# A change to a kernel

A Trainium2 kernel in raw Bass. Each change is traced through the code before it is run; then its result is given, and at the end why.

## The inputs

From the reference program:

~~~python
D_MODEL = 2048
BATCH = 1
SEQ = 256
DEPTH = 1
S5_WIDTH = D_MODEL // 2
S5_GROUP = 16
S5_GROUPS = S5_WIDTH // S5_GROUP
S5_STATE = 64
S5_DT_MIN = 0.001
S5_DT_MAX = 0.1
DN_HEADS = 8
DN_DK = 128
DN_DV = 128
DN_QK_WIDTH = DN_HEADS * DN_DK
DN_V_WIDTH = DN_HEADS * DN_DV
DN_CONV = 4
DN_CHUNK = 64
DN_DT_MIN = 0.001
DN_DT_MAX = 0.1
FFN_DIM = 5632
FFN_CONV = 3
NORM_EPS = 1e-6
OFF_U = S5_WIDTH
OFF_QKV = OFF_U + 2 * DN_QK_WIDTH + DN_V_WIDTH
OFF_Z = OFF_QKV + DN_V_WIDTH
OFF_BETA = OFF_Z + DN_HEADS
OFF_ALPHA = OFF_BETA + DN_HEADS
OFF_GS = OFF_ALPHA + D_MODEL
N_IN = OFF_GS + D_MODEL
SPLITS = [OFF_U, OFF_QKV, OFF_Z, OFF_BETA, OFF_ALPHA, OFF_GS]
GRID_W = 64
CTX_LEN = 256
D_MIX = D_MODEL
D_ATTN = D_MIX // 2
D_RWKV = D_MIX - D_ATTN
HEAD_DIM = 64
N_HEADS_A = D_ATTN // HEAD_DIM
N_KV_HEADS = 4
GQA_GROUP = N_HEADS_A // N_KV_HEADS
WINDOW = 128
BLOCK = 128
BAND = BLOCK + 2 * WINDOW
ROPE_BASE = 10000.0
RWKV_HEAD = 64
N_HEADS_R = D_RWKV // RWKV_HEAD
def setup_inputs(seed=0):
    out = dict(first_inputs(seed))
    for name, value in second_inputs(seed + 1).items():
        if name != "x":
            out[name + "_2"] = value
    return out
def setup_inputs(seed=0):
    import zlib
    import numpy as np
    out = dict(_drawn_inputs(seed))
    spreads = {}
    factors = {'mix_norm_w': 4.271,
     's5_log_dt': 38.352,
     's5_a_re': 64.0,
     's5_a_im': 38.128,
     's5_b_re': 52.584,
     's5_b_im': 54.912,
     's5_c_re': 53.32,
     's5_c_im': 53.736,
     'dn_norm_w': 8.0,
     'ffn_norm_w': 3.855,
     'final_norm_w': 2.742,
     'ada_b_2': 2.781,
     'norm1_g_2': 5.249,
     'norm2_g_2': 26.113,
     'attn_sink_2': 8.0,
     'w_up_2': 13.557,
     'k_k_2': 200.0,
     'k_a_2': 5.173,
     'lnx_g_2': 172.43,
     'lnx_b_2': 200.0,
     'w0_2': 3.664}
    for name, (base, spread) in spreads.items():
        noise = np.random.default_rng([zlib.crc32(name.encode()), seed]).standard_normal(out[name].shape)
        drawn = base * np.exp(spread * noise) if base else spread * noise
        out[name] = jnp.asarray(drawn.astype(out[name].dtype))
    for name, factor in factors.items():
        out[name] = (out[name] * factor).astype(out[name].dtype)
    return out
~~~

## The kernel

This version passes the check below. Parts that the changes do not touch are left out, as marked.

~~~python
import concourse.bass as bass
from concourse import mybir
from contextlib import ExitStack
import numpy as np
F32 = mybir.dt.float32
F32R = mybir.dt.float32r
U32 = mybir.dt.uint32
ALU = mybir.AluOpType
ACT = mybir.ActivationFunctionType
AX = mybir.AxisListType
ds = bass.ds
P = 128
# ... lines 13 to 30 left out
class Steps:
    def __init__(self, sem, names):
        self.sem, self.names, self.k = sem, names, 0
    def did(self, name):
        assert self.names[self.k % len(self.names)] == name, (self.names[self.k % len(self.names)], name)
        self.k += 1
        return self.sem
    def at(self, i, name):
        return self.sem, i * len(self.names) + (self.names.index(name) + 1)
    def before(self, i, bodies=1):
        return self.sem, i * (bodies * len(self.names))
# ... lines 42 to 55 left out
PARAMS = [("mix_norm", 16), ("ffn_norm", 16), ("final_norm", 16), ("a_re", 32), ("a_im", 32),
          ("log_dt", 32), ("s5_d", 8), ("conv", 96), ("dn_norm", 1), ("a_log", 1), ("dt_bias", 1),
          ("ffn_conv", 264), ("ada_b", 96), ("norm1", 16), ("norm2", 16), ("final2", 16),
          ("sink", 16), ("ts_prev", 28), ("ts_next", 28), ("w0", 16), ("a0", 16), ("k_k", 8),
# ... lines 60 to 65 left out
def program(nc, d):
    ctx = ExitStack()
    with ctx:
# ... lines 69 to 71 left out
        def sem(name):
            return ctx.enter_context(nc.semaphore(name))
        def steps(name, names):
            return Steps(sem(name), names.split())
# ... lines 76 to 160 left out
        par_in = sem("par_in")
        settled = sem("settled")
        x_in, x_back = sem("x_in"), sem("x_back")
        landed = [sem(f"landed{n}") for n in range(4)]
        hi_ready, lo_ready, used = sem("hi_ready"), sem("lo_ready"), sem("used")
        free = [sem(f"free{n}") for n in range(4)]
        out_done = sem("out_done")
        na = steps("na", "sq0 sq1 sq2 sq3 sqrt")
        nv = steps("nv", "var rec h0 h1 h2 h")
        np_ = steps("np_", "sum")
        sa = steps("split_act", "hi0 hi1 hi2 hi3")
        sv = steps("split_dve", "lo0 lo1 lo2 lo3")
        ab_in, ab_done, ab_read = sem("ab_in"), sem("ab_done"), sem("ab_read")
        conv_read = sem("conv_read")
        dv = sem("dve_chain")
# ... lines 176 to 196 left out
        def products(pe, rnd, k, tiles, bank, act_hi, act_lo, first, last, turn=None):
# ... lines 198 to 237 left out
        def norm_pe(pe, n):
# ... lines 239 to 242 left out
            mm.then_inc(np_.did("sum"), 1)
        def norm_dve(dve, n, w, out, x=x):
            dve.wait_ge(*np_.at(n, "sum"))
# ... lines 246 to 275 left out
        def freed(phase, i, per, o, r_off=0):
# ... lines 277 to 280 left out
        def settle(eng):
            eng.sem_inc(settled, 1)
# ... lines 283 to 287 left out
        ada_landed = [sem("ada_landed0"), sem("ada_landed1")]
        ada_used, ada_copied, ada_cols, ada_read = sem("ada_used"), sem("ada_copied"), sem("ada_cols"), sem("ada_read")
        cv_in, ada_zero, ada_sel_set = sem("cv_in"), sem("ada_zero"), sem("ada_sel_set")
        cva = steps("cva", "silu")
        q_names = " ".join
        s5_in, s5_ct_in = [sem("s5_in0"), sem("s5_in1")], [sem("s5_ct_in0"), sem("s5_ct_in1")]
        io_in, mask_in = sem("io_in"), sem("mask_in")
        s5ca = steps("s5_coef_act", "dt mag sin half")
        s5cv = steps("s5_coef_dve", "p1 p2 done")
        s5t = steps("s5_turns", "f0 f1 f2")
        s5g = steps("s5_trig", "sp sn hs sq cos")
        s5v = steps("s5_v", "c0 c1 c2 c3 v0 v1 v2 zr zi x0 x1 x2")
        s5_bu, s5_read, s5_sum, s5_gelu = sem("s5_bu"), sem("s5_read"), sem("s5_sum"), sem("s5_gelu")
        gate_done = sem("gate_done")
        una, unp = steps("unit_act", q_names([f"sq{p}" for p in range(8)] + ["sqrt"])), \
            steps("unit_pe", q_names([f"sum{p}" for p in range(8)] + [f"bc{p}" for p in range(8)]))
        unv = steps("unit_dve", q_names(["zero one hot s0 s1 eps rec"] + [f"mul{p}" for p in range(8)]))
        rwa = steps("rows_act", "beta exp ln ea egc kdec cols")
        rwv = steps("rows_dve", "neg g gc kdec")
        rwp = steps("rows_pe", "cols")
        dna = steps("dn_a", q_names(["e1 bv"] + [f"vn{c}" for c in range(NCH)] + ["sq o"]))
        dnv = steps("dn_v", q_names(["df kb el qg kg kd em at aqm aq init"]
                                    + [f"ur{c} st{c}" for c in range(NCH)] + ["var"]))
        dnp = steps("dn_p", q_names(["eg be gc kt kk kq vt"] + [f"ks{c} vn{c} o{c} st{c}" for c in range(NCH)] + ["sum"]))
        dn_wide = sem("dn_wide")
        dnta, dntv = steps("dn_tail_a", "sqrt"), steps("dn_tail_v", "rec o1 o2")
        inv = [(sem(f"inv_pe{a}"), sem(f"inv_dve{a}"), tuple(v[:, 2 * a:2 * a + 2, :] for v in (i_a, i_t, i_tt, i_p)),
                pa[2 * a:2 * a + 2], "tt") for a in range(2)]
        branch_done = sem("branch_done")
        glu_v = steps("glu_v", "out")
        mrg_v, mrg_a, mrg_lo = steps("mrg_v", "sum"), sem("mrg_hi"), sem("mrg_lo")
        branch_lo, ones_set = sem("branch_lo"), sem("ones_set")
        conv_sum = sem("conv_sum")
        CONV0 = 72
        ff_silu, ff_prod, ff_hi, ff_lo = sem("ff_silu"), sem("ff_prod"), sem("ff_hi"), sem("ff_lo")
# ... lines 323 to 628 left out
        def unit_act(act):
            for p in range(8):
                act.wait_ge(conv_read, 16)
                if p >= 2:
                    act.wait_ge(*unp.at(0, f"sum{p - 2}"))
# ... lines 634 to 641 left out
        def unit_pe(pe):
            yield
            for p in range(8):
# ... lines 645 to 652 left out
                mm.then_inc(unp.did(f"sum{p}"), 1)
# ... lines 654 to 669 left out
        def unit_dve(dve):
# ... lines 671 to 676 left out
            dve.tensor_reduce(n_s[S], ident[S, 0:8], AX.X, ALU.add).then_inc(unv.did("s0"), 1)
            dve.wait_ge(*unv.at(0, "s0"))
            dve.tensor_scalar(n_s[S], n_s[S], float(P) - 1.0, 1.0, ALU.mult, ALU.add).then_inc(unv.did("s1"), 1)
# ... lines 680 to 684 left out
            dve.wait_ge(*unv.at(0, "s1"))
# ... lines 686 to 760 left out
            return mm
        def as_wide(bank, like):
            n = like.shape[1]
            return bank[:, 0:n * P].rearrange("p (m s) -> p m s", m=n)
        def over(ap, like):
            return ap.broadcast_to([P, like.shape[1], P])
        def invert_pe(pe, n, sets):
            for l in range(1, 5):
                for by_pe, by_dve, (i_a, i_t, i_tt, i_p), b, want in sets:
                    pe.wait_ge(by_dve, n * 17 + (3 if l == 1 else 3 * l - 1))
                    each_of(pe, b[0], i_a, i_t).then_inc(by_pe, 1)
                yield
                for by_pe, by_dve, (i_a, i_t, i_tt, i_p), b, want in sets:
                    pe.wait_ge(by_dve, n * 17 + 3 * l + 1)
                    each_of(pe, b[1], i_tt, i_p).then_inc(by_pe, 1)
                yield
            for by_pe, by_dve, (i_a, i_t, i_tt, i_p), b, want in sets:
                pe.wait_ge(by_dve, n * 17 + 14)
                each_of(pe, b[0], i_a, i_t).then_inc(by_pe, 1)
            yield
            for by_pe, by_dve, (i_a, i_t, i_tt, i_p), b, want in sets:
                pe.wait_ge(by_dve, n * 17 + 16)
                (each_of(pe, b[1], i_tt, i_p) if want == "t" else each_of(pe, b[1], i_p, i_tt)).then_inc(by_pe, 1)
            yield
        def invert_dve(dve, n, sets, masks):
            for by_pe, by_dve, (i_a, i_t, i_tt, i_p), b, want in sets:
                dve.tensor_tensor(i_tt, i_a, over(masks[:, 0:1, :], i_p), ALU.mult).then_inc(by_dve, 1)
            for by_pe, by_dve, (i_a, i_t, i_tt, i_p), b, want in sets:
                dve.wait_ge(by_dve, n * 17 + 1)
                dve.tensor_tensor(i_tt, i_tt, over(ident[:].unsqueeze(1), i_p), ALU.add).then_inc(by_dve, 1)
            for by_pe, by_dve, (i_a, i_t, i_tt, i_p), b, want in sets:
                dve.wait_ge(by_dve, n * 17 + 2)
                dve.transpose(i_t, i_tt).then_inc(by_dve, 1)
            yield
            for l in range(1, 5):
                for by_pe, by_dve, (i_a, i_t, i_tt, i_p), b, want in sets:
                    dve.wait_ge(by_pe, n * 10 + 2 * l - 1)
                    dve.tensor_tensor(i_p, as_wide(b[0], i_p), over(masks[:, l:l + 1, :], i_p), ALU.mult).then_inc(by_dve, 1)
                yield
                for by_pe, by_dve, (i_a, i_t, i_tt, i_p), b, want in sets:
                    dve.wait_ge(by_pe, n * 10 + 2 * l)
                    dve.tensor_tensor(i_t, as_wide(b[1], i_p), i_t, ALU.add).then_inc(by_dve, 1)
                for by_pe, by_dve, (i_a, i_t, i_tt, i_p), b, want in sets:
                    dve.wait_ge(by_dve, n * 17 + 3 * l + 2)
                    dve.transpose(i_tt, i_t).then_inc(by_dve, 1)
                yield
            for by_pe, by_dve, (i_a, i_t, i_tt, i_p), b, want in sets:
                dve.wait_ge(by_pe, n * 10 + 9)
                dve.tensor_tensor(i_p, as_wide(b[0], i_p), over(masks[:, 5:6, :], i_p), ALU.mult).then_inc(by_dve, 1)
            yield
            for by_pe, by_dve, (i_a, i_t, i_tt, i_p), b, want in sets:
                dve.wait_ge(by_pe, n * 10 + 10)
                out = i_t if want == "t" else i_tt
                dve.tensor_tensor(out, as_wide(b[1], i_p), out, ALU.add).then_inc(by_dve, 1)
            yield
        def lower(ap, b, first=0):
            return ap.rearrange("p m (k s) -> p m k s", s=2 * b)[:, :, :, first:first + b]
        def packed(ap, b):
            return ap[:, :, 0:C // 2].rearrange("p m (k s) -> p m k s", s=b)
        def narrow(bank, first=0):
            return bank[:, first:first + 4 * C].rearrange("p (m s) -> p m s", m=4)
        def all4(mask):
# ... lines 823 to 831 stand in the diff
                        r = half(e ^ swap)
                        w = rhs[e][r, m, :]
                        o = outs[e][r, m * C:m * C + C]
# ... lines 835 to 842 stand in the diff
            for by_pe, by_dve, (i_a, i_t, i_tt, i_p), b, want in sets:
                pe.wait_ge(by_dve, n * 17 + (3 * l if l == 1 else 3 * l - 1))
            blocks_pe(pe, n, sets, 2 * l - 1, [s[3][0] for s in sets], [s[2][0] for s in sets], [s[2][1] for s in sets])
        def inv_sum_pe(pe, n, sets, l):
            for by_pe, by_dve, (i_a, i_t, i_tt, i_p), b, want in sets:
                pe.wait_ge(by_dve, n * 17 + (3 * l + 1))
            lhs = [i_p if l == 5 and want == "tt" else i_tt for _, _, (i_a, i_t, i_tt, i_p), b, want in sets]
            rhs = [i_tt if l == 5 and want == "tt" else i_p[:, :, 0:C // 2] for _, _, (i_a, i_t, i_tt, i_p), b, want in sets]
            blocks_pe(pe, n, sets, 2 * l, [s[3][1] for s in sets], lhs, rhs)
        def inv_first_dve(dve, n, sets):
            for by_pe, by_dve, (i_a, i_t, i_tt, i_p), b, want in sets:
                dve.tensor_tensor(i_tt, i_a, all4(0), ALU.mult).then_inc(by_dve, 1)
            for by_pe, by_dve, (i_a, i_t, i_tt, i_p), b, want in sets:
                dve.wait_ge(by_dve, n * 17 + 1)
                dve.tensor_tensor(i_tt, i_tt, all4(10), ALU.add).then_inc(by_dve, 1)
            for by_pe, by_dve, (i_a, i_t, i_tt, i_p), b, want in sets:
                dve.wait_ge(by_dve, n * 17 + 2)
                dve.transpose(i_t, i_tt).then_inc(by_dve, 1)
        def inv_mask_dve(dve, n, sets, l):
            w = 2 ** l
            for by_pe, by_dve, (i_a, i_t, i_tt, i_p), b, want in sets:
                dve.wait_ge(by_pe, n * 10 + (2 * l - 1))
                m = all4(l)
                if l == 5 and want == "tt":
                    dve.tensor_tensor(i_p, narrow(b[0]), m, ALU.mult).then_inc(by_dve, 1)
                else:
                    dve.tensor_tensor(packed(i_p, w), lower(narrow(b[0]), w), lower(m, w), ALU.mult)\
                       .then_inc(by_dve, 1)
        def inv_sum_dve(dve, n, sets, l):
            w = 2 ** l
            for by_pe, by_dve, (i_a, i_t, i_tt, i_p), b, want in sets:
                dve.wait_ge(by_pe, n * 10 + 2 * l)
                if l == 5 and want == "tt":
                    out = lower(i_tt, w, w)
                    dve.tensor_tensor(out, lower(narrow(b[1]), w, w), out, ALU.add).then_inc(by_dve, 1)
                else:
                    out = lower(i_t, w)
                    dve.tensor_tensor(out, packed(narrow(b[1]), w), out, ALU.add).then_inc(by_dve, 1)
            if l < 5:
                for by_pe, by_dve, (i_a, i_t, i_tt, i_p), b, want in sets:
                    dve.wait_ge(by_dve, n * 17 + (3 * l + 2))
                    dve.transpose(i_tt, i_t).then_inc(by_dve, 1)
        def tok(c):
            return c // 2, slice(C * (c % 2), C * (c % 2) + C)
        DN_TURNS = 27
        DN_SPAN = 4 * DN_TURNS
        DN_ADA = {}
        for _b in range(ADA_DN):
            _t = _b * DN_SPAN // ADA_DN
            for _c in range(4):
                DN_ADA[_t + 3 * _c] = ("chunk", 4 * (ADA_S5 + _b) + _c)
            DN_ADA[_t + 10] = ("row", ADA_S5 + _b)
            DN_ADA[_t + 12] = ("columns", ADA_S5 + _b)
            DN_ADA[_t + 14] = ("read", ADA_S5 + _b)
        def dn_in(i):
            return (qkv[:, 2 * i + o:2 * i + o + 2, :] for o in (0, 8, 16))
        def dn_act(act, i):
            yield
            act.wait_ge(*dnv.at(i, "df"))
            act.activation(d_e1[:], d_e1[:], ACT.Exp).then_inc(dna.did("e1"), 1)
            yield
            yield
            yield
            act.wait_ge(*dnp.at(i, "vt"))
# ... lines 907 to 949 left out
        def dn_dve(dve, i):
# ... lines 951 to 981 left out
            dve.tensor_tensor(i_a[:], b4(0), i_a[:], ALU.mult).then_inc(dnv.did("at"), 1)
# ... lines 983 to 1005 left out
            dve.wait_ge(*dnp.at(i, "sum"))
            dve.tensor_scalar(d_nr[:], b2(0), 1.0 / P, EPS, ALU.mult, ALU.add).then_inc(dnv.did("var"), 1)
            yield
        def dn_pe(pe, i):
# ... lines 1010 to 1032 left out
            each(lambda a, t, m, s: pe.transpose(pa[3][:, m], v[:, a, s], ident[:]), "vt")
# ... lines 1034 to 1064 left out
            pe.matmul(pa[0][:], ones[:], d_qg[:], start=True, stop=True).then_inc(dnp.did("sum"), 1)
# ... lines 1066 to 1131 left out
        zr = sb("zr", [8, T], A0)
        q = sb("q", [8, T], A0 + 8)
        ts0 = sb("ts0", [28], A0 + 78)
        AT = A0 + 78.25
        t_cos = sb("t_cos", [T], AT)
        t_sin = sb("t_sin", [T], AT + 1)
        t_perm = sb("t_perm", [P], AT + 2)
        t_rot = sb("t_rot", [T], AT + 2.5)
        t_band = sb("t_band", [2, T2], AT + 3.5)
        t_dg = sb("t_dg", [4, P], AT + 7.5)
        t_st = [sb(f"t_st{e}", [4, 4], AT + 9.5 + e / 16) for e in range(2)]
        t_v = sb("t_v", [4, T], A0 + 16)
        t_s = [sb(f"t_s{e}", [4, T2], H0 + 8 * e) for e in range(2)]
        t_pt = sb("t_pt", [4, 4, P], H0 + 16)
        def pair(name, shape, offset, size):
            return [sb(f"{name}{e}", shape, offset + e * size) for e in range(2)]
        R2, R3, R4, RAW = A0 + 16, A0 + 68, A0 + 78.25, 32
        k_s, k_a, k_kd = pair("k_s", [T], H0, 1), pair("k_a", [T], H0 + 2, 1), pair("k_kd", [T], H0 + 4, 1)
        k_cs, k_gi, k_gp = pair("k_cs", [T], H0 + 6, 1), pair("k_gi", [T], H0 + 8, 1), pair("k_gp", [T], H0 + 10, 1)
        k_nt = pair("k_nt", [4, C], H0 + 8, 1)
        k_x, k_bo = k_s[0], k_a[0]
        k_bh, k_kh = pair("k_bh", [T], H0 + 12, 1), pair("k_kh", [T], H0 + 14, 1)
        j_a = {x: pair(f"j_a_{x}", [4, C], H0 + 16 + 2 * n, 1) for n, x in enumerate("cl")}
        j_inv = {x: pair(f"j_inv_{x}", [4, C], H0 + 20 + 2 * n, 1) for n, x in enumerate("cl")}
        j_p, j_work = pair("j_p", [4, C], 76, 1), pair("j_work", [4, C], 78, 1)
        k_ah, k_g = pair("k_ah", [4, T], H0 + 24, 4), pair("k_g", [4, T], R2, 4)
        k_vt = sb("k_vt", [8, P], R2 + 8)
        k_rh = pair("k_rh", [2, T], R2 + 12, 2)
        k_bk = pair("k_bk", [2, 8, P], RAW, 8)
        k_nv = pair("k_nv", [4, 2, P], 16, 4)
        k_ab, k_ak = pair("k_ab", [2, 4, C], 24, 2), pair("k_ak", [2, 4, C], 60, 2)
        k_masks = sb("k_masks", [11, C], R3)
        k_bd = sb("k_bd", [P], R3 + 2.75)
        k_w = sb("k_w", [4, P], R3 + 3.25)
        k_vs = sb("k_vs", [T], R3 + 5.25)
        k_st = pair("k_st", [P], R3 + 6.25, 0.5)
        k_rst, k_nrm, k_gt = (sb(n, [T], R4 + o) for o, n in enumerate(("k_rst", "k_nrm", "k_gt")))
        k_bv = sb("k_bv", [2, T], R4 + 3)
        k_y, k_ln = sb("k_y", [T], R4 + 5), sb("k_ln", [T], R4 + 6)
        k_kk = sb("k_kk", [T2], R4 + 7)
        k_u = [sb("k_u0", [P], R3 + 7.25), sb("k_u1", [P], R4 + 9)]
        k_S, k_ur = pair("k_S", [P], 84.5, 0.5), pair("k_ur", [P], 85.5, 0.5)
        o_hi = sb("o_hi", [KD, T], H0, F32R)
        o_lo = sb("o_lo", [KD, T], H0 + 16, F32R)
        def order(e):
            return range(NCH) if e == 0 else range(NCH - 1, -1, -1)
        xc_in = sem("xc_in")
        att_in, rwk_in = sem("att_in"), sem("rwk_in")
        k_up_in, k_gate_in = sem("k_up_in"), sem("k_gate_in")
        rop = steps("rope_pe", "rot")
        rov = steps("rope_dve", "sin cos add")
        vtp, vta = sem("att_v_pe"), sem("att_v_act")
        asp, asv = steps("att_s_pe", "s0 s1 s2 s3"), steps("att_s_dve", "s0 s1 s2 s3 m0 m1 m2 m3 c n d")
        aea, agv = steps("att_e_act", "p0 p1 p2 p3 e"), steps("att_g_dve", "den r g0 g1 g2 g3")
        atp, ata = steps("att_t_pe", "t0 t1 t2 t3 o"), steps("att_t_act", "t0 t1 t2 t3 o")
        low_a = sem("low_act")
        PERIOD = ("O C V C P O V C V O P C V C O V P C V C P V O C P V C P V C P V C P V C P").split()
        def by_chunk(first, per_chunk, x):
            out = []
            for s in range(NCH):
                for n in per_chunk(s, x == "l" and s == NCH - 1, x == "c" and s == 0):
                    out += [n.format(e=e, s=s) if "{e}" in n else n.format(s=s) for e in range(2)]
# ... lines 1194 to 1200 stand in the diff
                                                        for e in range(2))
                          + lat(x, "rh0 rh1 bo2 ") + "kq sq im0 im1 nt0 nt1 " + lat(x, "ab0 ab1 ak0 ak1 ") + "eps "
                          + lat(x, "bv ") + "rec kk") for x in "cl"}
        ch_p = {x: steps(f"ch_p_{x}", by_chunk([], lambda s, end, zero: ([] if zero else ["ks{e}_{s}"]) + ["u{e}_{s}"]
                         + ["d{e}_{s}"], x)) for x in "cl"}
        ch_a = {x: steps(f"ch_a_{x}", by_chunk([], lambda s, end, zero: ["u{e}_{s}"], x)) for x in "cl"}
        ch_v = {x: steps(f"ch_v_{x}", " ".join(
            ("" if x == "c" and s == 0 else f"ur0_{s} ur1_{s} ")
            + ("" if x == "l" and s == NCH - 1 else "sa0_0 sa1_0" if x == "c" and s == 0
               else f"sa0_{s} sa1_{s} sb0_{s} sb1_{s}") for s in range(NCH))) for x in "cl"}
        po_p, po_a, po_v = steps("po_p", "mean gate var"), steps("po_a", "y0 gt sq sqrt"), \
# ... lines 1212 to 1218 stand in the diff
        def mix_scales(dve, link, row, scale, g):
            link(dve.scalar_tensor_tensor(nscale[:, row, :], scale, 1.0, pcol(g, 0, KD), ALU.add, ALU.mult))
        def project2(pe):
            def piece(rnd, k, o, half, wide, turn):
                tiles = [(s, half * 8 + s) for s in range(8)]
                if not wide:
                    return products(pe, rnd, k, tiles, o % 4, h_hi, h_lo, half == 0, half == 1, turn)
                if turn is not None:
                    pe.wait_ge(free[o % 4], turn)
                pe.wait_ge(lo_ready, rnd * 8 + k + 1)
                for n, (s, t) in enumerate(tiles):
                    hi, lo = (w[:, k % 4, s * P:s * P + P] for w in (w_hi, w_lo))
                    for w, part in ((lo, 0), (hi, 1), (hi, 0)):
                        mm = pe.matmul(po[o % 4][:].rearrange("p (s t) -> p s t", s=2), w, hh[:, ::-1, part, t, :],
                                       start=half == 0 and n == 0 and w is lo,
                                       stop=half == 1 and n == 7 and w is hi and part == 0)
                return mm
            def part(rounds, r_off, wide):
                with pe.Fori(0, rounds) as i:
                    for k in range(8):
                        turn = i + (TURN0["w_in2"] + r_off) if k % 2 == 0 else None
                        piece(i + (ROUND0["w_in2"] + r_off), k, k // 2, k % 2, wide(k // 2), turn).then_inc(used, 1)
            part(5, 0, lambda o: True)
            part(1, 5, lambda o: o < 2)
            under = under_q_pe(pe)
            for r in range(6, 10):
                for k in range(8):
                    turn = r + TURN0["w_in2"] if k % 2 == 0 else None
                    piece(r + ROUND0["w_in2"], k, k // 2, k % 2, False, turn).then_inc(used, 1)
                    next(under)
        def shifted(dve, out, src, n, wide, at, inc):
            if wide:
                out, src = (v.rearrange("p (s t) -> p s t", s=2) for v in (out, src))
                a, b = (slice(None), slice(1, T)), (slice(None), slice(0, T - 1))
            else:
                a, b = (slice(1, T),), (slice(0, T - 1),)
            P0 = (slice(None),)
            dve.tensor_scalar(out, src, ts0[:, n], None, ALU.mult).then_inc(shift_sum, 1)
            dve.wait_ge(shift_sum, at + 1)
            dve.scalar_tensor_tensor(out[P0 + a], src[P0 + b], par[:, ds_of(COL["ts_prev"], n)], out[P0 + a],
                                     ALU.mult, ALU.add).then_inc(shift_sum, 1)
            dve.wait_ge(shift_sum, at + 2)
            dve.scalar_tensor_tensor(out[P0 + b], src[P0 + a], par[:, ds_of(COL["ts_next"], n)], out[P0 + b],
                                     ALU.mult, ALU.add).then_inc(inc, 1)
        shift_sum = sem("shift_sum")
        def ds_of(col, n):
            return ds(n.start + col, 1) if not isinstance(n, slice) else slice(col + n.start, col + n.start + 1)
        ROPE_AT = {0: 0, 2: 1, 9: 2, 11: 3, 13: 4, 15: 5, 18: 6, 21: 7, 24: 8, 27: 9}
        VT_AT = {4: 0, 6: 1}
        def rope_tile(n):
            return kv[:, n, T:T2] if n < 2 else q[:, n - 2, :]
        def under_q_pe(pe):
            for s in range(32):
                if s in ROPE_AT:
                    n = ROPE_AT[s]
                    pe.wait_ge(att_in, 64)
                    pe.wait_ge(*(freed("w_in2", 0, 4, n, 4) if n < 2 else freed("w_in2", (n - 2) // 4, 4, (n - 2) % 4, 6)))
                    pe.wait_ge(*rov.before(n))
                    pe.matmul(pa[0][:, 0:T], t_perm[:], rope_tile(n), start=True, stop=True).then_inc(rop.did("rot"), 1)
                if s in VT_AT:
                    j = VT_AT[s]
                    pe.wait_ge(*freed("w_in2", 0, 4, 2 + j, 4))
# ... lines 1281 to 1341 left out
        def att_exp_act(act, b, heads):
            st = t_st[b % 2]
            for n in heads:
# ... lines 1345 to 1394 left out
        def ffn_up_act(act, phase, f, round_act):
            def body(i, rnd, k):
# ... lines 1397 to 1404 left out
                if k % 4 == 3:
                    act.wait_ge(ff_prod, j + (KF * f + 1))
                    settle(act)
# ... lines 1408 to 1466 left out
        def rk_pool(pool):
# ... lines 1468 to 1472 left out
            pool.wait_ge(*pre_p["l"].at(0, "a1"))
            load(1, 0, k_up_in)
            with pool.Fori(1, 7) as j:
                pool.wait_ge(*pre_p["l"].at(j, "a1"))
                settle(pool)
                load(j + 1, 0, k_up_in)
                pool.wait_ge(*po_p.at(j - 1, "gate"))
                settle(pool)
# ... lines 1481 to 1487 left out
                    next(stream, None)
        def phases(eng, prep, inverse, chunk, post):
            def tile(j, q, behind=True):
                woven(C=chunk(eng, j, "c", q), V=inverse(eng, j, "l"), P=prep(eng, j + 1, "c", 1 - q),
                      O=post(eng, j - 1, 1 - q) if behind else None)
                woven(C=chunk(eng, j, "l", q), V=inverse(eng, j + 1, "c"), P=prep(eng, j + 1, "l", 1 - q))
            woven(P=prep(eng, 0, "c", 0))
            woven(V=inverse(eng, 0, "c"), P=prep(eng, 0, "l", 0))
            tile(0, 0, False)
            with eng.Fori(0, 3) as i:
                tile(i * 2 + 1, 1)
                tile(i * 2 + 2, 0)
            woven(C=chunk(eng, 7, "c", 1), V=inverse(eng, 7, "l"), O=post(eng, 6, 0))
            woven(C=chunk(eng, 7, "l", 1))
            woven(O=post(eng, 7, 1))
        def slot(x, q):
            return 2 * q + (x == "l")
        def inv_no(j, x):
            return j * 2 + (x == "l")
        def cols_of(x):
            return slice(off(x), off(x) + T)
        def two(bank, first=0):
            return bank[:, first:first + T].rearrange("p (n c) -> p n c", n=2)
        def first_unit(j, x):
            return isinstance(j, int) and j == 0 and x == "c"
        def prep_pe(pe, j, x, q):
            A, V, Q = pre_a[x], pre_v[x], pre_p[x]
            H, U = cols_of(x), slot(x, q)
            pe.wait_ge(k_up_in, j * 16 + 16)
            if x == "l":
                pe.wait_ge(*pre_v["c"].at(j, "kk"))
            elif not first_unit(j, x):
                pe.wait_ge(*pre_v["l"].at(j - 1, "kk"))
            settle(pe)
            for n, name in enumerate("sa"):
                for e in range(2):
                    pe.matmul(I[e][:, n * T:n * T + T], k_w[half(e), n, :], zl[half(e), n, H], start=True, stop=True)\
                      .then_inc(Q.did(f"{name}{e}"), 1)
            yield
            pe.wait_ge(*V.at(j, "vs"))
            behind = x == "c" and not (isinstance(j, int) and j < 2)
            if behind:
                pe.wait_ge(*po_a.at(j - 2, "gt"))
            for n in range(2):
                mm = pe.transpose(I[2][:, n * P:n * P + P], k_vs[:, n * P:n * P + P], ident[:])
            mm.then_inc(Q.did("vt"), 1)
            yield
            for e in range(2):
                pe.wait_ge(*V.at(j, f"kh{e}"))
                if e:
                    pe.wait_ge(*A.at(j, "vt"))
                elif behind:
                    pe.wait_ge(*po_v.at(j - 2, "eps"))
                for m, src in enumerate((k_bh, k_kh)):
                    for n in range(2):
                        o = (2 * m + n) * P
                        mm = pe.transpose(I[3 - e][:, o:o + P], src[e][:, n * P:n * P + P], ident[:])
                mm.then_inc(Q.did(f"bk{e}"), 1)
                yield
            def here(v, a, n, r):
                o = n * P + r * C
                if any(v is w for w in k_ah):
                    return v[half(a), U, o:o + C]
                return v[half(a), q, o:o + C] if any(v is w for w in k_rh) else v[half(a), o:o + C]
            def heads(swap, bank, w, m):
                settle(pe)
                for n in range(2):
                    for r in range(2):
                        mm = []
                        for e in range(2):
                            a = e ^ swap
                            o = (2 * a + n) * C
                            mm.append(pe.matmul(bank[e][half(r), o:o + C], here(w[e], a, n, r), here(m[e], a, n, r),
                                                start=True, stop=True))
# ... lines 1562 to 1582 stand in the diff
                        for e in range(2):
# ... lines 1584 to 1591 stand in the diff
                pe.wait_ge(*V.at(j, "rh1"))
                heads(0, I[0:2], k_bh, k_rh)[1].then_inc(Q.did("bh"), 1)
                pe.wait_ge(*Q.at(j, "bh"))
                for e, mm in enumerate(heads(1, I[0:2], k_bh, k_rh)):
                    mm.then_inc(Q.did(f"ab{e}"), 1)
            yield
            if x == "l":
                pe.wait_ge(*V.at(j, "ab1"))
                heads(0, I[0:2], k_kh, k_rh)[1].then_inc(Q.did("kh"), 1)
                pe.wait_ge(*Q.at(j, "kh"))
                for e, mm in enumerate(heads(1, I[0:2], k_kh, k_rh)):
                    mm.then_inc(Q.did(f"ak{e}"), 1)
            pe.wait_ge(*V.at(j, "sq"))
            pe.wait_ge(*A.at(j, "nv0"))
            pe.matmul(I[2][:, 0:T], k_bd[:], k_nrm[:], start=True, stop=True).then_inc(Q.did("sum"), 1)
            if x == "l":
                pe.wait_ge(*A.at(j, "nv1"))
                pe.matmul(I[3][:, 0:T], k_bd[:], k_bo[:], start=True, stop=True).then_inc(Q.did("bonus"), 1)
            yield
            yield
        def prep_act(act, j, x, q):
            A, V, Q = pre_a[x], pre_v[x], pre_p[x]
            U = slot(x, q)
            B = slice(2 * U, 2 * U + 2)
            for n, (out, col) in enumerate(((k_s, "w0"), (k_a, "a0"))):
                for e in range(2):
                    act.wait_ge(*Q.at(j, f"a{e}"))
                    settle(act)
                    act.activation(out[e][:], I[e][:, n * T:n * T + T], ACT.Sigmoid,
                                   bias=par[:, ds(j + (COL[col] + 8 * e), 1)]).then_inc(A.did(f"{'sa'[n]}{e}"), 1)
            yield
            act.wait_ge(*Q.at(j, "vt"))
            act.activation(k_vt[:, B], two(I[2]), ACT.Copy).then_inc(A.did("vt"), 1)
            for e in range(2):
                act.wait_ge(*V.at(j, f"sm{e}"))
                act.activation(k_gi[e][:], k_cs[e][:], ACT.Exp, scale=DECAY).then_inc(A.did(f"gi{e}"), 1)
                act.activation(k_gp[e][:], k_gp[e][:], ACT.Exp, scale=-DECAY).then_inc(A.did(f"gp{e}"), 1)
                act.activation(k_g[e][:, U], k_cs[e][:], ACT.Exp, scale=-DECAY).then_inc(A.did(f"g{e}"), 1)
                yield
                act.wait_ge(*Q.at(j, f"bk{e}"))
                act.activation(k_bk[e][:, :, B], I[3 - e][:].rearrange("p (m n c) -> p m n c", m=2, n=2), ACT.Copy)\
                   .then_inc(A.did(f"bk{e}"), 1)
            yield
            yield
            yield
            for e in range(2):
                act.wait_ge(*Q.at(j, f"nv{e}"))
                act.activation(k_nv[e][:, U], two(I[2 + e]), ACT.Copy).then_inc(A.did(f"nv{e}"), 1)
            yield
            act.wait_ge(*V.at(j, "eps"))
            act.activation(k_nrm[:], k_nrm[:], ACT.Sqrt).then_inc(A.did("sqrt"), 1)
            yield
        def prep_dve(dve, j, x, q):
            A, V, Q = pre_a[x], pre_v[x], pre_p[x]
            H, U = cols_of(x), slot(x, q)
            def then(ins, name):
                ins.then_inc(V.did(name), 1)
                dve.wait_ge(*V.at(j, name))
            def signal(ins, name):
                ins.then_inc(V.did(name), 1)
            def scale(name, e=0):
                return par[:, ds(j + (COL[name] + 8 * e), 1)]
            def tile(v, h=H):
                return v[:, ds(j, 1), h].rearrange("p a t -> p (a t)")
            zr_j = tile(zr, slice(0, T))
            signal(dve.tensor_copy(k_vs[:], tile(zv)), "vs")
            yield
            for e in range(2):
                dve.wait_ge(*A.at(j, f"s{e}"))
                s, b = (k_s[e][:], k_cs[e][:]) if e == 0 else (k_s[e][:, ::-1], k_cs[e][:, ::-1])
                then(dve.tensor_tensor_scan(b, k_rst[:], s, 0.0, ALU.mult, ALU.add), f"cs{e}")
                signal(dve.tensor_tensor(k_gp[e][:], k_cs[e][:], k_s[e][:], ALU.subtract), f"sm{e}")
                dve.wait_ge(*A.at(j, f"a{e}"))
                then(dve.tensor_scalar(k_kd[e][:], k_a[e][:], 1.0, scale("k_a"), ALU.subtract, ALU.mult), f"t{e}")
                then(dve.scalar_tensor_tensor(k_kd[e][:], k_kd[e][:], 1.0, tile(zk), ALU.add, ALU.mult), f"kd{e}")
                then(dve.tensor_tensor(k_bh[e][:], k_kk[:, H], k_a[e][:], ALU.mult), f"b0{e}")
                dve.wait_ge(*A.at(j, f"gi{e}"))
                signal(dve.tensor_tensor(k_bh[e][:], k_bh[e][:], k_gi[e][:], ALU.mult), f"b1{e}")
                signal(dve.tensor_tensor(k_kh[e][:], k_kd[e][:], k_gi[e][:], ALU.mult), f"kh{e}")
                dve.wait_ge(*A.at(j, f"gp{e}"))
                signal(dve.tensor_tensor(k_ah[e][:, U], k_kk[:, H], k_gp[e][:], ALU.mult), f"ah{e}")
# ... lines 1673 to 1676 left out
            if x == "l":
                for e in range(2):
                    dve.wait_ge(*A.at(j, f"g{e}"))
                    signal(dve.tensor_tensor(k_rh[e][:, q], zr_j, k_g[e][:, U], ALU.mult), f"rh{e}")
# ... lines 1681 to 1693 left out
            for e in range(2):
                dve.wait_ge(*Q.at(j, f"im{e}"))
                signal(dve.tensor_tensor(j_a[x][e][:], narrow(I[e]), all4(6), ALU.mult), f"im{e}")
            for e in range(2):
                m = 6 + 2 * e
                dve.wait_ge(*Q.at(j, f"nt{e}"))
                signal(dve.tensor_tensor(k_nt[e][:], narrow(I[2 + e]), all4(m), ALU.mult), f"nt{e}")
            yield
            if x == "l":
                for e in range(2):
                    m = 7 + 2 * e
                    dve.wait_ge(*Q.at(j, f"ab{e}"))
                    signal(dve.tensor_tensor(k_ab[e][:, q], narrow(I[e]), all4(m), ALU.mult), f"ab{e}")
            yield
            if x == "l":
                for e in range(2):
                    m = 7 + 2 * e
                    dve.wait_ge(*Q.at(j, f"ak{e}"))
                    signal(dve.tensor_tensor(k_ak[e][:, q], narrow(I[e]), all4(m), ALU.mult), f"ak{e}")
            dve.wait_ge(*Q.at(j, "sum"))
            signal(dve.tensor_scalar(k_nrm[:], I[2][:, 0:T], 1e-12, None, ALU.max), "eps")
            if x == "l":
                dve.wait_ge(*Q.at(j, "bonus"))
                signal(dve.tensor_tensor(k_bv[:, q], I[3][:, 0:T], tile(zv), ALU.mult), "bv")
# ... lines 1718 to 1722 left out
        def inverse_pe(pe, j, x):
            yield
            pe.wait_ge(j_done[1][1], inv_no(j, x) * 17 + 3)
            settle(pe)
# ... lines 1727 to 1733 left out
        def inverse_dve(dve, j, x):
            dve.wait_ge(*pre_v[x].at(j, "im1"))
# ... lines 1736 to 1742 left out
        def chunk_pe(pe, j, x, q):
            A, V, Q = ch_a[x], ch_v[x], ch_p[x]
            U = slot(x, q)
            for s in range(NCH):
# ... lines 1747 to 1754 left out
                if not zero:
                    for e in range(2):
# ... lines 1757 to 1759 left out
                        pe.matmul(X[e][half(c % 2), 0:P], k_ah[e][:, U, c * C:c * C + C], k_S[e][:],
                                  start=True, stop=True).then_inc(Q.did(f"ks{e}_{s}"), 1)
                yield
                for e in range(2):
# ... lines 1764 to 1769 left out
                    settle(pe)
# ... lines 1771 to 1774 left out
                    mm.then_inc(Q.did(f"u{e}_{s}"), 1)
                yield
                for e in range(2):
# ... lines 1778 to 1784 left out
                    if x == "l":
                        o = slice(T + c * C, T + c * C + C)
                        pe.matmul(X[e][:, o], k_S[e][:], k_rh[e][:, q, c * C:c * C + C], start=True, stop=False)
# ... lines 1788 to 1792 left out
                    mm.then_inc(Q.did(f"d{e}_{s}"), 1)
# ... lines 1794 to 1803 left out
        def chunk_dve(dve, j, x, q):
            V, Q = ch_v[x], ch_p[x]
            U = slot(x, q)
            for s in range(NCH):
                zero, end = x == "c" and s == 0, x == "l" and s == NCH - 1
                if not zero:
                    for e in range(2):
                        c = order(e)[s]
                        r, n = half(c % 2), c // 2
                        dve.wait_ge(*Q.at(j, f"ks{e}_{s}"))
# ... lines 1814 to 1818 left out
                for e in range(2):
# ... lines 1820 to 1824 left out
                    dve.wait_ge(*Q.at(j, f"d{e}_{s}"))
# ... lines 1826 to 1838 left out
        def post_pe(pe, j, q):
            yield
            pe.wait_ge(*po_v.at(j, "y1"))
            settle(pe)
            pe.matmul(I[3][:, 0:T], k_bd[:], k_y[:], start=True, stop=True).then_inc(po_p.did("mean"), 1)
            pe.wait_ge(k_gate_in, j * 16 + 16)
            pe.matmul(I[2][:, 0:T], k_w[:, 2, :], zg[:, 0, :], start=True, stop=False)
            pe.matmul(I[2][:, 0:T], k_w[0:32, 3, :], zg[0:32, 1, :], start=False, stop=True)\
# ... lines 1847 to 1849 left out
            pe.matmul(I[3][:, 0:T], k_bd[:], k_ln[:], start=True, stop=True).then_inc(po_p.did("var"), 1)
            yield
        def post_act(act, j, q):
# ... lines 1853 to 1856 left out
            act.activation(k_gt[:], I[2][:, 0:T], ACT.Copy).then_inc(po_a.did("gt"), 1)
# ... lines 1858 to 1864 left out
        def post_dve(dve, j, q):
# ... lines 1866 to 1876 left out
            dve.scalar_tensor_tensor(k_y[:], I[3][:, 0:T], -1.0 / 64, k_y[:], ALU.mult, ALU.add).then_inc(po_v.did("yc"), 1)
            yield
            dve.wait_ge(*po_p.at(j, "var"))
            dve.tensor_scalar(k_ln[:], I[3][:, 0:T], 1.0 / 64, 64e-5, ALU.mult, ALU.add).then_inc(po_v.did("eps"), 1)
# ... lines 1881 to 1891 left out
        def first_keys_dve(dve):
# ... lines 1893 to 1895 left out
            dve.wait_ge(*k0p.at(0, "sum"))
# ... lines 1897 to 1933 left out
        def block2_act(act, round_act):
# ... lines 1935 to 1941 left out
            def on_kv(i, rnd, k):
                if k % 2:
                    act.wait_ge(used, rnd * 8 + k + 1)
                    settle(act)
# ... lines 1946 to 2062 left out
        def block2_pe(pe):
# ... lines 2064 to 2083 left out
            pe.matmul(pa[2][:, 0:T], k_bd[:], k_nrm[:], start=True, stop=True).then_inc(k0p.did("sum"), 1)
# ... lines 2085 to 2093 left out
        def chunk_rows(name, per=1):
# ... lines 2095 to 2166 left out
        def _(act):
# ... lines 2168 to 2195 left out
            def on_qkv(i, rnd, k):
                def silu(o):
                    act.wait_ge(*freed("w_in", i, 4, o, 2))
                    settle(act)
# ... lines 2200 to 2221 left out
            def on_merge(i, rnd, k):
                act.wait_ge(*mrg_v.at(i * 8 + k, "sum"))
                o = ds(i * 8 + k, 1)
                settle(act)
# ... lines 2226 to 2237 left out
        def _(dve):
# ... lines 2239 to 2302 left out
            def on_merge(i, rnd, k):
# ... lines 2304 to 2310 left out
                dve.tensor_tensor(g, g, sg[:, 1, :], ALU.add).then_inc(mrg_v.did("sum"), 1)
# ... lines 2312 to 2387 left out
    same = (t[:, None] // C) == (t[None, :] // C)
# ... lines 2389 to 2393 left out
    before = same & (t[:, None] < t[None, :])
# ... lines 2395 to 2405 left out
    two = np.arange(16)
# ... lines 2407 to 2428 left out
    one = lambda v: np.pad(np.asarray(v, f32)[:, None], ((0, P - len(v)), (0, 0)))
# ... lines 2430 to 2458 left out
def block2_layout(a, out, parts):
# ... lines 2460 to 2466 left out
    heads = [h for j in range(8) for h in ((j, 4 + j) if j < 4 else (4 + j, 8 + j))]
    q_cols = np.concatenate([np.arange(64) + 64 * h for h in heads])
# ... lines 2469 to 2487 left out
    parts.update({
        "ada_b": cols(g["ada_b"][0]), "norm1": cols(g["norm1_g"][0]), "norm2": cols(g["norm2_g"][0]),
        "final2": cols(g["final_norm_g"]), "sink": np.tile(g["attn_sink"][0][heads], (P, 1)),
        "ts_prev": ts(g["ts_prev"][0]), "ts_next": ts(g["ts_next"][0]),
        "w0": np.concatenate([cols(g["w0"][0, e]) for e in range(2)], 1),
        "a0": np.concatenate([cols(g["a0"][0, e]) for e in range(2)], 1),
# ... lines 2494 to 2498 left out
    same = (t[:, None] // C) == (t[None, :] // C)
# ... lines 2500 to 2526 left out
~~~

## The check

Each version is built for the chip and then run in the instruction-level simulator with its race detector on. The run must end, and the outputs must be finite and agree with the reference within bounds. A version can fail by a data race, a semaphore race, a deadlock, NaN or inf, wrong values, a read of memory that it has not written, or a refusal by the build. The simulator fills memory that was never written with NaN and refuses most reads of bytes that still belong to an earlier tile.

## Change 1, to the kernel above

~~~diff
--- before.py
+++ after.py
@@ -823,9 +823,8 @@
             return k_masks[:, mask:mask + 1, :].broadcast_to([P, 4, C])
         def blocks_pe(pe, n, sets, k, outs, lhs, rhs):
             for swap in range(2):
-                if swap:
-                    pe.wait_ge(j_half, n * 10 + k)
-                settle(pe)
+                if not swap:
+                    settle(pe)
                 mm = [None, None]
                 for m in range(4):
                     for e in range(2):
@@ -835,8 +834,6 @@
                         if w.shape[1] < C:
                             o, w = o.rearrange("p (a s) -> p a s", a=2), w.unsqueeze(1).broadcast_to([C, 2, C // 2])
                         mm[e] = pe.matmul(o, lhs[e][r, m, :], w, start=True, stop=True)
-                if swap == 0:
-                    mm[1].then_inc(j_half, 1)
             for e in range(2):
                 mm[e].then_inc(sets[e][0], 1)
         def inv_mask_pe(pe, n, sets, l):
@@ -1194,7 +1191,7 @@
             return " ".join(first + out)
         def lat(x, names):
             return names if x == "l" else ""
-        pre_p = {x: steps(f"pre_p_{x}", "s0 s1 a0 a1 vt bk0 bk1 hd im0 im1 nt0 nt1 hv nv0 nv1 "
+        pre_p = {x: steps(f"pre_p_{x}", "s0 s1 a0 a1 vt bk0 bk1 hd0 hd1 im0 im1 nt0 nt1 nv0 nv1 "
                           + lat(x, "bh ab0 ab1 kh ak0 ak1 ") + "sum " + lat(x, "bonus")) for x in "cl"}
         pre_a = {x: steps(f"pre_a_{x}", "s0 s1 a0 a1 vt gi0 gp0 g0 bk0 gi1 gp1 g1 bk1 nv0 nv1 sqrt") for x in "cl"}
         pre_v = {x: steps(f"pre_v_{x}", "vs " + " ".join(f"cs{e} sm{e} t{e} kd{e} b0{e} b1{e} kh{e} ah{e} " + lat(x, f"bo{e} ")
@@ -1212,7 +1209,6 @@
             steps("po_v", "y1 yc eps rec n1 n2 add out")
         k0a, k0v, k0p = steps("k0_act", "sqrt"), steps("k0_dve", "kq sq eps rec kk"), steps("k0_pe", "sum")
         X, I, inv_bank = (pa[2], po[2]), (pa[0], po[0], pa[1], po[1]), (pa[3], po[3])
-        j_half = sem("jinv_half")
         j_done = [(sem(f"jinv_pe{e}"), sem(f"jinv_dve{e}")) for e in range(2)]
         jinv = {x: [j_done[0] + ((j_a[x][0][:], j_work[0][:], j_inv[x][0][:], j_p[0][:]), (inv_bank[0], inv_bank[0]), "tt"),
                     j_done[1] + ((j_a[x][1][:], j_inv[x][1][:], j_work[1][:], j_p[1][:]), (inv_bank[1], inv_bank[1]), "t")] for x in "cl"}
@@ -1562,21 +1558,21 @@
                 return mm
             pe.wait_ge(*V.at(j, "ah1"))
             pe.wait_ge(*A.at(j, "a1"))
-            heads(0, I[0:2], (k_bh[0], k_ah[1]), (k_ah[0], k_bh[1]))
+            heads(0, I[0:2], (k_bh[0], k_ah[1]), (k_ah[0], k_bh[1]))[1].then_inc(Q.did("hd0"), 1)
             pe.wait_ge(*A.at(j, "bk1"))
-            heads(0, I[2:4], k_kh, k_ah)[1].then_inc(Q.did("hd"), 1)
-            yield
-            pe.wait_ge(*Q.at(j, "hd"))
+            heads(0, I[2:4], k_kh, k_ah)[1].then_inc(Q.did("hd1"), 1)
+            yield
+            pe.wait_ge(*Q.at(j, "hd0"))
             for e, mm in enumerate(heads(1, I[0:2], (k_bh[0], k_ah[1]), (k_ah[0], k_bh[1]))):
                 mm.then_inc(Q.did(f"im{e}"), 1)
+            pe.wait_ge(*Q.at(j, "hd1"))
             for e, mm in enumerate(heads(1, I[2:4], k_kh, k_ah)):
                 mm.then_inc(Q.did(f"nt{e}"), 1)
             yield
             pe.wait_ge(*V.at(j, "nt1"))
             for swap in range(2):
-                if swap:
-                    pe.wait_ge(*Q.at(j, "hv"))
-                settle(pe)
+                if not swap:
+                    settle(pe)
                 for a in range(2):
                     for n in range(2):
                         mm = []
@@ -1584,8 +1580,6 @@
                             r, o = half(e ^ swap), n * P + 64 * a
                             mm.append(pe.matmul(I[2 + e][r, o:o + 64], k_nt[e][r, 2 * a + n, :],
                                                 k_vt[r, 2 * U + n, half(a)], start=True, stop=True))
-                if swap == 0:
-                    mm[1].then_inc(Q.did("hv"), 1)
             for e in range(2):
                 mm[e].then_inc(Q.did(f"nv{e}"), 1)
             if x == "l":
~~~

### Trace

**Step 1. The hunks in order.**
- Hunk 1 (`blocks_pe`): `pe.wait_ge(j_half, n * 10 + k)` goes, and `settle(pe)` runs on pass 0 only. Banks: `inv_bank = (pa[3], po[3])`.
- Hunk 2 (`blocks_pe`): the `j_half` increment after pass 0 goes.
- Hunk 3: in `pre_p`, `hd ... hv` becomes `hd0 hd1`, with `hv` dropped.
- Hunk 4: the semaphore `j_half` is no longer made.
- Hunk 5 (`prep_pe`): each first-pass `heads` call gets its own increment, and each second pass waits for its own. Banks: I[0..3].
- Hunk 6 (`prep_pe`, `nv` loop): the wait on `hv` between the passes and the second `settle` go. Banks: I[2], I[3].
- Hunk 7: the `hv` increment goes.

**Step 2. Tiles of `blocks_pe`.** C is 64: `o.rearrange(... a=2)` with `[C, 2, C // 2]` fits that, as do halves of 128 partitions. `r = half(e ^ swap)`, and both `lhs[e][r, m, :]` and `outs[e][r, m*C:m*C+C]` use r.
- Pass 0: e=0 takes rows 0–63 and writes partitions 0–63 of pa[3]. e=1 takes rows 64–127 and writes partitions 64–127 of po[3].
- Pass 1: e=0 takes rows 64–127 and writes partitions 64–127 of pa[3]. e=1 takes rows 0–63 and writes partitions 0–63 of po[3].

Each bank now gets writes from two row tiles with no wait between them. Can the m=3 matmul of pass 0 and the m=0 matmul of pass 1 collide in pa[3]? They write quadrants 0–1 and quadrants 2–3 respectively. The Trainium skill's PSUM page gives the measured TensorE collision as different row tiles of one tiling mode into one bank × 32-partition quadrant, and says different quadrants of one bank may be accessed at the same time. It also quotes a broader vendor sentence, that different row tiles cannot access one bank at once. On the measured rule the two passes do not meet. The broader sentence remains as a risk for step 8.

**Step 3. Do later readers still wait for both passes?** The only increments are `mm[e].then_inc(sets[e][0], 1)` after pass 1. For e=0 that is the m=3 matmul on rows 64–127. DVE in `inv_mask_dve` waits `n * 10 + (2 * l - 1)` and reads `narrow(b[0])`, including partitions 0–63 from pass 0. Formerly the PE wait for `j_half` also covered that half. Is the pass-0 write complete when the pass-1 increment fires? The Trainium skill's TensorE page says matmuls start and complete in program order, also across packed row and column tiles, so an increment on the last tile is enough. Pass 0 precedes pass 1 on the one queue, so both halves have landed.

The counts are unchanged: one increment per set per call. With l=1 the calls bring 1 and 2, with l=3 they bring 5 and 6, and with l=5 they bring 9 and 10. DVE waits for 1, 2, 5, 6, 9 and 10, plus n·10.

**Step 4. Operands and bank reuse in `blocks_pe`.** Did the removed wait also protect an operand? `inv_mask_pe` waits `by_dve` for every set before the call: 3 for l=1, 8 for l=3, 14 for l=5. `inv_sum_pe` waits 4, 10 and 16 likewise. All come before pass 0, and the kept `settle` follows them. Pass 1 reads the other halves of the same tensors, which full-width DVE instructions wrote before those counts.

The first and second products of a level share a bank. The second starts only after DVE's masking count, 3l+1, and that instruction is the one that read the bank, so no read is overtaken. Every matmul has `start=True, stop=True`, and nothing accumulates across passes. The flag clear touches only the written quadrants.

**Step 5. The name list.** `did` order in `prep_pe` is s0 s1 a0 a1 vt bk0 bk1 hd0 hd1 im0 im1 nt0 nt1 nv0 nv1, then bh ab0 ab1 kh ak0 ak1 for "l", then sum, and bonus for "l". This is the new list exactly. Its length for "c" is 16 (formerly 16 with hd and hv), and 23 for "l". The builder's assertion in `did` holds.

`hd0` is count 8 and `hd1` is count 9 in trip 0. At j=1 for "c" they are 24 and 25, and at j=7 they are 120 and 121. Outside waits on a0, vt, bk, im, nt, nv and sum go through `at`, so im0 moving from position 9 to 10 is followed everywhere. The left-out lines cannot be searched for a leftover `hd`, `hv` or `j_half`; the printed ones have none.

**Step 6. `heads`: does it need its wait, and does it still have it?** Output is `bank[e][half(r), ...]` with operand rows `half(a)`, a = e ^ swap. In I[0], pass 0 uses rows 0–63 and writes both partition halves. Pass 1 uses rows 64–127 and writes both halves too. That is one quadrant from two row tiles, a real collision if not separated.
- The second pass on I[0:2] waits `hd0`, attached to the last e=1 matmul of that pair's first pass. The e=0 ones precede it in program order.
- The second pass on I[2:4] waits `hd1`, likewise.

Between them, the first pass on I[2:4] may still run when the second pass on I[0:2] starts, which is new. Those are different banks. Each `heads` begins with `settle`, so its wait has a following instruction. Could `hd0` at 8 be met by another increment? PE alone increments it, in order: 8 is hd0 and 9 is hd1. The wait for `hd1` at 9 could only be met early by im0 or im1, which are issued after `hd1`. So no alias arises.

**Step 7. The `nv` loop.** `r = half(e ^ swap)` selects both the rows of `k_nt[e][r, ...]` and `k_vt[r, ...]` and the output partitions of `I[2 + e][r, o:o + 64]`. This has the pattern of step 2: pass 0 on I[2] is rows 0–63 to partitions 0–63, and pass 1 is rows 64–127 to 64–127. Quadrants are disjoint.

`V.at(j, "nt1")` precedes both passes; DVE's nt0 comes before it on the same counter, so I[2] and I[3] are both read out. `k_vt` was written by ACT's "vt", which PE waited for under `if e:`. ACT copies I[2] after nv0, carried by the last pass-1 matmul on I[2]; matmuls after it touch I[3]. Program-order completion covers pass 0 as in step 3. The later "sum" matmul into I[2] waits `A nv0`, and "bonus" into I[3] waits `A nv1`.

**Step 8. Weighing.** Every reader keeps a covering increment, and the waits where two row tiles share a quadrant stay. The waits removed are exactly those where row half and output half go together. The riskiest new access is pass 1 into pa[3] while pass 0 may still write it. It is closed by `o = outs[e][r, m * C:m * C + C]` with the same `r`, which makes the quadrants disjoint. What remains is a detector that judges row tiles by the whole bank, which would report a data race. The forecast is that the version passes.

Verdict before the run: it passes the check (chance of passing: 82 in 100).

### Result

The version passed the check. It also gave the right result on a Trainium2 chip.

## Why change 1 passed

A near version failed with a data race:

~~~text
PsumBankConflict: PSUM bank conflict (core 0): PE WRITE(pa0) and the earlier PE WRITE(pa0) both use PSUM bank 4, partitions 0-31, and nothing orders them: the earlier instruction is PE instruction #15128 and engine PE is only synchronized with PE instructions through #15123. PSUM collision: two Tensor Engine matmuls from different row tiles (stationary operands at SBUF partitions 0 and 64, tiling mode 64x64) write the same PSUM bank quadrant (partitions 0-63 and 0-63) without ordering. The PE array runs different row tiles of one tiling mode concurrently; on trn2 this is NRT error 1004 (PSUM_COLLISION) at 4 or more fp32 columns per matmul and silently wrong sums at 1-2 columns.
[cut]
~~~

From that version to this one (the hunks that bear on the fault; one other is left out):

~~~diff
--- before.py
+++ after.py
@@ -1192,6 +1192,6 @@
         def lat(x, names):
             return names if x == "l" else ""
-        pre_p = {x: steps(f"pre_p_{x}", "s0 s1 a0 a1 vt bk0 bk1 im0 im1 nt0 nt1 nv0 nv1 "
-                          + lat(x, "ab0 ab1 ak0 ak1 ") + "sum " + lat(x, "bonus")) for x in "cl"}
+        pre_p = {x: steps(f"pre_p_{x}", "s0 s1 a0 a1 vt bk0 bk1 hd0 hd1 im0 im1 nt0 nt1 nv0 nv1 "
+                          + lat(x, "bh ab0 ab1 kh ak0 ak1 ") + "sum " + lat(x, "bonus")) for x in "cl"}
         pre_a = {x: steps(f"pre_a_{x}", "s0 s1 a0 a1 vt gi0 gp0 g0 bk0 gi1 gp1 g1 bk1 nv0 nv1 sqrt") for x in "cl"}
         pre_v = {x: steps(f"pre_v_{x}", "vs " + " ".join(f"cs{e} sm{e} t{e} kd{e} b0{e} b1{e} kh{e} ah{e} " + lat(x, f"bo{e} ")
@@ -1560,11 +1559,12 @@
             pe.wait_ge(*V.at(j, "ah1"))
             pe.wait_ge(*A.at(j, "a1"))
-            heads(0, I[0:2], (k_bh[0], k_ah[1]), (k_ah[0], k_bh[1]))
+            heads(0, I[0:2], (k_bh[0], k_ah[1]), (k_ah[0], k_bh[1]))[1].then_inc(Q.did("hd0"), 1)
             pe.wait_ge(*A.at(j, "bk1"))
-            heads(0, I[2:4], k_kh, k_ah)
-            yield
-            settle(pe)
+            heads(0, I[2:4], k_kh, k_ah)[1].then_inc(Q.did("hd1"), 1)
+            yield
+            pe.wait_ge(*Q.at(j, "hd0"))
             for e, mm in enumerate(heads(1, I[0:2], (k_bh[0], k_ah[1]), (k_ah[0], k_bh[1]))):
                 mm.then_inc(Q.did(f"im{e}"), 1)
+            pe.wait_ge(*Q.at(j, "hd1"))
             for e, mm in enumerate(heads(1, I[2:4], k_kh, k_ah)):
                 mm.then_inc(Q.did(f"nt{e}"), 1)
@@ -1585,5 +1585,6 @@
             if x == "l":
                 pe.wait_ge(*V.at(j, "rh1"))
-                heads(0, I[0:2], k_bh, k_rh)
+                heads(0, I[0:2], k_bh, k_rh)[1].then_inc(Q.did("bh"), 1)
+                pe.wait_ge(*Q.at(j, "bh"))
                 for e, mm in enumerate(heads(1, I[0:2], k_bh, k_rh)):
                     mm.then_inc(Q.did(f"ab{e}"), 1)
@@ -1591,5 +1592,6 @@
             if x == "l":
                 pe.wait_ge(*V.at(j, "ab1"))
-                heads(0, I[0:2], k_kh, k_rh)
+                heads(0, I[0:2], k_kh, k_rh)[1].then_inc(Q.did("kh"), 1)
+                pe.wait_ge(*Q.at(j, "kh"))
                 for e, mm in enumerate(heads(1, I[0:2], k_kh, k_rh)):
                     mm.then_inc(Q.did(f"ak{e}"), 1)
~~~

It could most easily break in `heads`. There `r` picks the output half and `a = e ^ swap` the operand half. In I[0], which is pa[0], pass 0 reads stationary partitions 0–63 and pass 1 reads 64–127, and both write both partition halves. Two row tiles thus share a quadrant.

The lines that order them are the increments `hd0` and `hd1` and the waits `pe.wait_ge(*Q.at(j, "hd0"))` and `pe.wait_ge(*Q.at(j, "hd1"))`, the first for I[0:2] and the second for I[2:4]; `bh` and `kh` do the same on I[0:2] for "l".

The near version lacked all four pairs. Its message names exactly this: two PE writes to pa0, stationary partitions 0 and 64, output partitions 0–63 for both. Which of the calls on I[0:2] collided is not named: the pairs now ordered by `hd0`, `bh` and `kh` all write pa[0] in this way.

The waits this change drops, on `j_half` and `hv`, separated passes whose rows and output share one `r`, so the quadrants differ. The rule, different row tiles of one tiling mode in one bank quadrant need ordering, is in the message and in the Trainium skill's PSUM page. Readers wait only on the last matmuls; the skill's TensorE page says matmuls complete in program order.

The trace in hindsight. The forecast was right. Step 6 decided it, with steps 2 and 7: waits stay where row tiles share a quadrant and go where they do not.

One slip, step 1: "Hunk 7: the `hv` increment goes" counts seven; the diff prints six headers, the `prep_pe` and `nv` edits sharing the fifth. The counts in step 4 (3, 8, 14 and 4, 10, 16) and step 5 (16 and 23 names, `hd0` at 8, 24, 120) recount correctly.

Step 2 left a doubt, the broader vendor sentence on row tiles in one bank. The simulator enforces quadrants, and the chip run gave the right result with both passes unordered in pa[3], which supports the quadrant rule here without proving that the passes overlapped. Step 5 noted that left-out lines could hold a stale name; the build settles that.

To carry over. When a wait between two groups of TensorE matmuls of one tiling mode is removed, compare the stationary operand's row half with the output's partition half: a wait that protects nothing else may go where each row tile keeps its own quadrants of the bank, and a wait or an explicit drain must stay where two row tiles write one quadrant.
